# Bank choice and release wait for one of the seven value-projection products in the per-head attention stage

A Trainium2 kernel in raw Bass, reviewed for correctness before it was run.

## The reference

~~~python
import jax, jax.numpy as jnp
from jax import lax
import numpy as np
D_MODEL = 2048
BATCH = 1
SEQ = 512
DEPTH = 1
GLA_HEADS = 4
GLA_KEY_WIDTH = D_MODEL // 2
GLA_VAL_WIDTH = D_MODEL
GLA_DK = GLA_KEY_WIDTH // GLA_HEADS
GLA_DV = GLA_VAL_WIDTH // GLA_HEADS
GLA_GATE_RANK = 16
GLA_GATE_NORMALIZER = 16.0
GLA_CHUNK = 64
CONV_CHANNELS = D_MODEL
CONV_KERNEL = 31
PEER_HEADS = 8
PEER_N_KEYS = 128
PEER_N_EXPERTS = PEER_N_KEYS * PEER_N_KEYS
PEER_DKEY = 256
PEER_HALF = PEER_DKEY // 2
PEER_TOPK = 16
PEER_TOKEN_BLOCK = 128
EPS = 1e-6
IN_SIZES = (GLA_KEY_WIDTH, GLA_KEY_WIDTH, GLA_VAL_WIDTH, GLA_VAL_WIDTH,
            GLA_GATE_RANK, GLA_GATE_RANK, 2 * CONV_CHANNELS, D_MODEL, D_MODEL)
IN_WIDTH = 2 * GLA_KEY_WIDTH + 2 * GLA_VAL_WIDTH + 2 * GLA_GATE_RANK + 2 * CONV_CHANNELS + 2 * D_MODEL
kernel_name = "hybrid_gla_conformer_peer_encoder"
def _rmsnorm(x, g):
    xf = x.astype(jnp.float32)
    y = xf * lax.rsqrt(jnp.mean(xf * xf, axis=-1, keepdims=True) + EPS)
    return (y * g.astype(jnp.float32)).astype(x.dtype)
def _layernorm(x, g, b):
    xf = x.astype(jnp.float32)
    mu = jnp.mean(xf, axis=-1, keepdims=True)
    xc = xf - mu
    y = xc * lax.rsqrt(jnp.mean(xc * xc, axis=-1, keepdims=True) + EPS)
    return (y * g.astype(jnp.float32) + b.astype(jnp.float32)).astype(x.dtype)
def _to_heads(t, n_heads):
    B, S, W = t.shape
    return t.reshape(B, S, n_heads, W // n_heads).transpose(0, 2, 1, 3)
def _gla_scan(q, k, v, log_a, strict):
    B, H, S, dk = q.shape
    dv = v.shape[-1]
    nc = S // GLA_CHUNK
    def chunks(t):
        return jnp.moveaxis(t.reshape(B, H, nc, GLA_CHUNK, t.shape[-1]), 2, 0)
    mask = jnp.tril(jnp.ones((GLA_CHUNK, GLA_CHUNK), bool), -1 if strict else 0)[:, :, None]
    def step(state, inp):
        qc, kc, vc, gc = inp
        b = jnp.cumsum(gc.astype(jnp.float32), axis=2)
        inter = jnp.einsum('bhid,bhde->bhie', qc * jnp.exp(b), state)
        diff = b[:, :, :, None, :] - b[:, :, None, :, :]
        decay = jnp.where(mask, jnp.exp(jnp.where(mask, diff, 0.0)), 0.0)
        scores = jnp.einsum('bhid,bhjd,bhijd->bhij', qc, kc, decay)
        intra = jnp.einsum('bhij,bhje->bhie', scores, vc)
        b_last = b[:, :, -1:, :]
        new_state = (jnp.exp(b_last[:, :, 0, :])[..., None] * state
                     + jnp.einsum('bhjd,bhje->bhde', kc * jnp.exp(b_last - b), vc))
        return new_state, inter + intra
    state0 = jnp.zeros((B, H, dk, dv), jnp.float32)
    _, o = lax.scan(step, state0, (chunks(q), chunks(k), chunks(v), chunks(log_a)))
    return jnp.moveaxis(o, 0, 2).reshape(B, H, S, dv)
def _peer(h, w_q, keys, u_tab, v_tab):
    T, D = h.shape
    def block(hb):
        tb = hb.shape[0]
        q = (hb @ w_q).reshape(tb, PEER_HEADS, 2, PEER_HALF)
        s = jnp.einsum('thcd,hcnd->thcn', q, keys).astype(jnp.float32)
        s_top, i_top = lax.top_k(s, PEER_TOPK)
        cand_s = s_top[:, :, 0, :, None] + s_top[:, :, 1, None, :]
        cand_i = i_top[:, :, 0, :, None] * PEER_N_KEYS + i_top[:, :, 1, None, :]
        cand_s = cand_s.reshape(tb, PEER_HEADS, PEER_TOPK * PEER_TOPK)
        cand_i = cand_i.reshape(tb, PEER_HEADS, PEER_TOPK * PEER_TOPK)
        best_s, best_pos = lax.top_k(cand_s, PEER_TOPK)
        idx = jnp.take_along_axis(cand_i, best_pos, axis=-1)
        gate = jax.nn.softmax(best_s, axis=-1)
        u = jnp.take(u_tab, idx, axis=0)
        act = jax.nn.gelu(jnp.einsum('thkd,td->thk', u, hb).astype(jnp.float32), approximate=False)
        w = (gate * act).astype(hb.dtype)
        return jnp.einsum('thk,thkd->td', w, jnp.take(v_tab, idx, axis=0))
    out = lax.map(block, h.reshape(T // PEER_TOKEN_BLOCK, PEER_TOKEN_BLOCK, D))
    return out.reshape(T, D)
def setup_inputs(seed: int = 0) -> dict:
    key = jax.random.key(seed)
    ks = jax.random.split(key, 24)
    L, D = DEPTH, D_MODEL
    def nrm(k, shape, scale):
        return jax.random.normal(k, shape, jnp.float32) * scale
    return {
        "x": nrm(ks[0], (BATCH, SEQ, D), 1.0),
        "norm1_g": 1.0 + nrm(ks[1], (L, D), 0.02),
        "w_in": nrm(ks[2], (L, D, IN_WIDTH), D ** -0.5),
        "gla_gk_fwd_w": nrm(ks[3], (L, GLA_GATE_RANK, GLA_KEY_WIDTH), GLA_GATE_RANK ** -0.5),
        "gla_gk_fwd_b": nrm(ks[4], (L, GLA_KEY_WIDTH), 0.1),
        "gla_gk_bwd_w": nrm(ks[5], (L, GLA_GATE_RANK, GLA_KEY_WIDTH), GLA_GATE_RANK ** -0.5),
        "gla_gk_bwd_b": nrm(ks[6], (L, GLA_KEY_WIDTH), 0.1),
        "gla_onorm_g": 1.0 + nrm(ks[7], (L, GLA_HEADS, GLA_DV), 0.02),
        "gla_w_o": nrm(ks[8], (L, GLA_VAL_WIDTH, D), GLA_VAL_WIDTH ** -0.5),
        "conv_w": nrm(ks[9], (L, CONV_KERNEL, CONV_CHANNELS), CONV_KERNEL ** -0.5),
        "conv_b": nrm(ks[10], (L, CONV_CHANNELS), 0.01),
        "conv_ln_g": 1.0 + nrm(ks[11], (L, CONV_CHANNELS), 0.02),
        "conv_ln_b": nrm(ks[12], (L, CONV_CHANNELS), 0.01),
        "conv_w_pw2": nrm(ks[13], (L, CONV_CHANNELS, D), CONV_CHANNELS ** -0.5),
        "w_out": nrm(ks[14], (L, D, D), D ** -0.5),
        "norm2_g": 1.0 + nrm(ks[15], (L, D), 0.02),
        "peer_w_q": nrm(ks[16], (L, D, PEER_HEADS * PEER_DKEY), D ** -0.5),
        "peer_keys": nrm(ks[17], (L, PEER_HEADS, 2, PEER_N_KEYS, PEER_HALF), PEER_HALF ** -0.5),
        "peer_u": nrm(ks[18], (L, PEER_N_EXPERTS, D), D ** -0.5),
        "peer_v": nrm(ks[19], (L, PEER_N_EXPERTS, D), PEER_HEADS ** -0.5),
        "final_norm_g": 1.0 + nrm(ks[20], (D,), 0.02),
    }
def reference(x, norm1_g, w_in, gla_gk_fwd_w, gla_gk_fwd_b, gla_gk_bwd_w, gla_gk_bwd_b,
              gla_onorm_g, gla_w_o, conv_w, conv_b, conv_ln_g, conv_ln_b, conv_w_pw2, w_out,
              norm2_g, peer_w_q, peer_keys, peer_u, peer_v, final_norm_g):
    B, S, D = x.shape
    offsets = np.cumsum(IN_SIZES)[:-1].tolist()
    for l in range(DEPTH):
        h = _rmsnorm(x, norm1_g[l])
        proj = h @ w_in[l]
        q, k, v, og, gkf, gkb, glu, ga, gb = jnp.split(proj, offsets, axis=-1)
        qh = _to_heads(q, GLA_HEADS) * (GLA_DK ** -0.5)
        kh = _to_heads(k, GLA_HEADS)
        vh = _to_heads(v, GLA_HEADS)
        log_af = jax.nn.log_sigmoid((gkf @ gla_gk_fwd_w[l] + gla_gk_fwd_b[l]).astype(jnp.float32)) / GLA_GATE_NORMALIZER
        log_ab = jax.nn.log_sigmoid((gkb @ gla_gk_bwd_w[l] + gla_gk_bwd_b[l]).astype(jnp.float32)) / GLA_GATE_NORMALIZER
        o_f = _gla_scan(qh, kh, vh, _to_heads(log_af, GLA_HEADS), False)
        flip = lambda t: jnp.flip(t, axis=2)
        o_b = flip(_gla_scan(flip(qh), flip(kh), flip(vh), flip(_to_heads(log_ab, GLA_HEADS)), True))
        o = (o_f + o_b).transpose(0, 2, 1, 3)
        o = _rmsnorm(o, gla_onorm_g[l])
        o = (o * jax.nn.silu(og.reshape(B, S, GLA_HEADS, GLA_DV))).reshape(B, S, GLA_VAL_WIDTH).astype(x.dtype)
        y_a = o @ gla_w_o[l]
        a_in, a_gate = jnp.split(glu, 2, axis=-1)
        u = a_in * jax.nn.sigmoid(a_gate)
        u = lax.conv_general_dilated(u, conv_w[l][:, None, :], window_strides=(1,),
                                     padding=[(CONV_KERNEL // 2, CONV_KERNEL // 2)],
                                     dimension_numbers=('NWC', 'WIO', 'NWC'),
                                     feature_group_count=CONV_CHANNELS) + conv_b[l]
        u = jax.nn.silu(_layernorm(u, conv_ln_g[l], conv_ln_b[l]))
        y_b = u @ conv_w_pw2[l]
        merged = jax.nn.sigmoid(ga) * y_a + jax.nn.sigmoid(gb) * y_b
        x = x + merged @ w_out[l]
        h2 = _rmsnorm(x, norm2_g[l]).reshape(B * S, D)
        x = x + _peer(h2, peer_w_q[l], peer_keys[l], peer_u[l], peer_v[l]).reshape(B, S, D)
    return _rmsnorm(x, final_norm_g)
_drawn_inputs = setup_inputs
def setup_inputs(seed=0):
    import zlib
    import numpy as np
    out = dict(_drawn_inputs(seed))
    spreads = {}
    factors = {'gla_gk_fwd_b': 3.084,
     'gla_gk_bwd_b': 3.06,
     'gla_onorm_g': 46.358,
     'conv_b': 4.042,
     'conv_ln_g': 40.974,
     'conv_ln_b': 80.518,
     'final_norm_g': 23.715,
     'norm2_g': 15.858}
    for name, (base, spread) in spreads.items():
        noise = np.random.default_rng([zlib.crc32(name.encode()), seed]).standard_normal(out[name].shape)
        drawn = base * np.exp(spread * noise) if base else spread * noise
        out[name] = __import__('jax').numpy.asarray(drawn.astype(out[name].dtype))
    for name, factor in factors.items():
        out[name] = (out[name] * factor).astype(out[name].dtype)
    return out
~~~

## The kernel before

This version passed the check below.

Parts that the change does not touch are left out, as marked.

~~~python
import concourse.bass as bass
from concourse import mybir
from contextlib import ExitStack
import numpy as np
P = 128
F32 = mybir.dt.float32
U32 = mybir.dt.uint32
I32 = mybir.dt.int32
ALU = mybir.AluOpType
ACT = mybir.ActivationFunctionType
AX = mybir.AxisListType
D = 2048
T = 512
KT = D // P
NB = T // P
HEADS = 4
DK = 256
DV = 512
MT = DK // P
RANK = 16
TAPS = 31
PAD = TAPS // 2
EPS = 1e-6
PH = 8
NK = 128
TOP = 16
REF = P // 2
CLAMP = 16.0 * 80.0
LOW = -3.0e38
WQ, WK, WOG, WGLU, WGATE, WGA, WGB = 0, 8, 16, 32, 48, 64, 80
OV, OOG, OGK = 2048, 4096, 6144
R_N1, R_CB, R_LG, R_LB, R_CW = 0, 1, 2, 3, 4
R_GK = R_CW + TAPS
R_N2 = R_GK + 1
R_ON = R_N2 + 1
ROWS = R_ON + 1
# ... lines 37 to 39 left out
GL = P + PAD
KEEP = P - PAD
TN = T1 - PAD
TILE = 2048
RING = 4
QUART = KT // 4
HEAD_TILES = 8
HALF_TILE = TILE // 2
(P1, P2, P5, P6, P3, P7, P4) = range(7)
(E1, E5) = (1, 2)
(U2, C11, C12_PART, C12, U3, C22, C21) = range(1, 8)
PRODUCTS, COPIES, ADDS = 21, 6, 21
SUMS = 16
# ... lines 53 to 71 left out
UNITS = NB * PH
SIDE = 3 * PH
SLOTS = 4
WHOLE_UNITS = 2 * PH + 1
WHOLE = WHOLE_UNITS * TOP
STEPS = UNITS * TOP
BLOCK3 = SIDE * TOP
HALF = D // 2
ROW2 = HALF + D
EXPERTS = NK * NK
PITCH = EXPERTS
SLOTS2 = 5
AHEAD = 6
GROUPS = EXPERTS // 512
# ... lines 86 to 88 left out
TURN_AT = (6, 20, 32, 43, 55, 64, 73, 82, 90)
OG_AT = (4, 7)
OG_AT_FIRST = (6, 9)
IT_AT = (2, 5)
X1_AT = 89
GB_FIRST_AT = (7, 8)
GB_AT = 89
XC_AT, SQUARE_AT = 93, 94
RSTD_AT = 97
PW_AT = 99
# ... lines 99 to 102 left out
FIND_AT = 6
PAIR_UNIT = 2 * PH - 3
FIRST_OF_PAIR, SECOND_OF_PAIR = (0, 3, 6), (7, 12, 13)
EARLY = {0: 3, 1: 4, 2: 5, 3: 6}
BEHIND_HEAD = {1: 2, 2: 4, 3: 5}
# ... lines 108 to 114 left out
DOTS_STEPS = tuple(P + 91 + 5 * g // 3 for g in range(GROUPS))
assert DOTS_STEPS[-1] < WHOLE - 1
COPY_AT = 11
CLOSE_AT = BLOCK3 + 1
COPY3_AT = TOP // 2
PARTS_AT = (1, 2, 4, 5, 7, 8, 9, 10)
EXP_AT = 11
GATE_OUT_AT = 12
SCORES_AT = 13
SUMS_AT, ROOTS_AT, SCALE_AT = 9, 12, 14
QUERY_FROM, QUERY_STEP = 4, 4
# ... lines 126 to 145 left out
def hybrid_block(nc, x, x_t, col_rows, w_in, w_v, w_ga, w_gb, w_gk, gk_f_w, gk_b_w, w_o, w_oq, w_pw2, w_pwq, w_out, norm2_g, w_q,
# ... lines 147 to 150 left out
    with ctx:
        def sb(name, shape, dt=F32):
            return ctx.enter_context(nc.sbuf_tensor(name, shape, dt))
        def sem(name):
            return ctx.enter_context(nc.semaphore(name))
# ... lines 156 to 167 left out
        YB = KT * T
        YB = KT * T
        RU, MG = YB, YB + 2 * SLOTS * D
        SG = MG + 4096
# ... lines 172 to 285 left out
        REST = PH - 1
# ... lines 287 to 340 left out
        ps = [ctx.enter_context(nc.psum_tensor(f"bank{n}", [P, 512], F32)) for n in range(8)]
# ... lines 342 to 366 left out
        z_ln = sem("z_ln")
        z_dif = sem("z_dif")
        z_dec = sem("z_dec")
        z_qk = sem("z_qk")
        w_sum = sem("w_sum")
        summed = sem("summed")
        z_reach = sem("z_reach")
        sc_mm = sem("sc_mm")
        sc_ev = sem("sc_ev")
        sc_done = sem("sc_done")
        o_mm = sem("o_mm")
        o_sum = sem("o_sum")
        o_ms = sem("o_ms")
        o_root = sem("o_root")
        o_added = sem("o_added")
        o_stat = sem("o_stat")
        ot_ev = sem("ot_ev")
        pair = {}
        for name in ("glu0", "m0", "glu1", "ma1", "mb1", "m2"):
            pair[name] = dict(gate=sem(name + "_gate"), sig=sem(name + "_sig"), val=sem(name + "_val"),
                              use=sem(name + "_use"))
        cv0_done = sem("cv0_done")
        cv1_done = sem("cv1_done")
        tap1 = sem("tap1")
        og0 = dict(mm=sem("og0_mm"), sig=sem("og0_sig"), used=sem("og0_used"))
        og1 = dict(mm=sem("og1_mm"), sig=sem("og1_sig"), used=sem("og1_used"))
        ln0, ln1 = ({what: sem(f"ln{n}_{what}")
                     for what in ("sum", "xc", "sq", "ms", "root", "scaled", "act")}
                    for n in range(2))
        ln0["added"] = sem("ln0_added")
        ln1["sq_used"] = sem("ln1_sq_used")
        mg0_done = sem("mg0_done")
        mg0_tr = sem("mg0_tr")
        mg0_ev = sem("mg0_ev")
        mg1_done = sem("mg1_done")
        out0 = dict(mm=sem("out0_mm"), free=sem("out0_free"))
        out1 = dict(mm=sem("out1_mm"), free=sem("out1_free"))
        out2 = dict(mm=sem("out2_mm"), free=sem("out2_free"))
        n2_sum = sem("n2_sum")
        n2_ms = sem("n2_ms")
        n2_root = sem("n2_root")
        n2_h = sem("n2_h")
        n2_tr = sem("n2_tr")
        n2_ev = sem("n2_ev")
        keys_in = sem("keys_in")
        pq_mm = sem("pq_mm")
        pq_ev = sem("pq_ev")
        s_mm = sem("s_mm")
        s_ev = sem("s_ev")
        sm_in = sem("sm_in")
        sm_exp = sem("sm_exp")
        s_free = sem("s_free")
        idx_ready = sem("idx_ready")
        dotted = sem("dotted")
        row_used = sem("row_used")
        act_done = sem("act_done")
        w_ready = sem("w_ready")
        diag1_ready = sem("diag1_ready")
        mix1_free = sem("mix1_free")
        uv_ready = [sem(f"uv_ready{s}") for s in range(SLOTS2)]
        a_ready = [sem(f"a_ready{s}") for s in range(AHEAD)]
        sum_used = sem("sum_used")
        u_mm = sem("u_mm")
        u_ev = sem("u_ev")
        u_out = [sem(f"u_out{n}") for n in range(2)]
        fin_bank = sem("fin_bank")
        fin_part = sem("fin_part")
        fin_sum = sem("fin_sum")
        fin_ms = sem("fin_ms")
        fin_root = sem("fin_root")
        fin_y = sem("fin_y")
        fin_y_act = sem("fin_y_act")
        fin_last = sem("fin_last")
        fin_gain = sem("fin_gain")
        out_done = sem("out_done")
        block = ctx.enter_context(nc.Block())
        x_d = x[0].rearrange("(b p) d -> b p d", p=P)
        out_d = out[0].rearrange("(b p) d -> b p d", p=P)
        def block_of(a, b):
            return a[:, :, bass.ds(b * P, P)]
        def by_tile(a):
            return a.rearrange("p (k j) -> p k j", j=P)
        def slot_all(n):
            return wring[:, (n % RING) * TILE:(n % RING + 1) * TILE]
        def w_tile(n):
            return view(wring, (n % RING) * TILE, KT, P)
        def w_quart(n):
            return view(wring, (n % RING) * TILE, QUART, 512)
        def token_half(t):
            return slice(t * (T // 2), (t + 1) * (T // 2))
        def quarter_of(which, j, t):
            if which == 2:
                return v_tok[:, 2 * t:2 * t + 2, j * (DV // 2):(j + 1) * (DV // 2)]
            return (qT, kT)[which][:, j, token_half(t)]
        def in_bank(which, bank):
            if which == 2:
                return ps[bank][:].rearrange("p (b c) -> p b c", c=DV // 2)
            return ps[bank][:, 0:T // 2]
        SCALES = (DK ** -0.5, 1.0, 1.0)
        def bank_of(which, product):
            return 4 + (7 * which + product + 3) % 4
        def product_count(h, which, product):
            return h * PRODUCTS + (7 * which + product + 1)
        def weight_half(slot, first):
            return wring[:, slot * TILE + first * HALF_TILE:slot * TILE + (first + 1) * HALF_TILE]
        def weight_cols(slot, j):
            return w_quart(slot)[:, :, j * (DV // 2):(j + 1) * (DV // 2)]
        def reached(m, first, count):
            at = m * NB * NB + first
            return reach[:, at:at + (count - 1) * (NB + 1) + 1:NB + 1, :]
        def reach_flat(m, first, count):
            at = m * NB * NB + first
            return reach[:, at:at + count, :].rearrange("p b t -> p (b t)")
        def weight_sums(eng, do, n, set_of, a11, a12, a21, a22):
            s1, s2, s4 = set_of
            do(s1, a21, a22, ALU.add).then_inc(w_sum, 1)
            eng.wait_ge(w_sum, n + 1)
            do(s2, s1, a11, ALU.subtract).then_inc(w_sum, 1)
            eng.wait_ge(w_sum, n + 2)
            do(s4, a12, s2, ALU.subtract).then_inc(w_sum, 1)
            do(a21, a11, a21, ALU.subtract).then_inc(w_sum, 1)
        def column_sums(eng, do, h, which):
            slot = 2 * which
            eng.wait_ge(w_in_slot[slot], 16 * (2 * h + 1))
            eng.wait_ge(w_in_slot[slot + 1], 16 * (2 * h + 1))
            weight_sums(eng, do, h * SUMS + 4 * which, sum_sets[which], weight_half(slot, 0), weight_half(slot, 1),
                        weight_half(slot + 1, 0), weight_half(slot + 1, 1))
        def value_sums(eng, do, h, chunk):
            slot = 2 * chunk
            eng.wait_ge(w_in_slot[slot], 16 * (2 * h + 2))
            eng.wait_ge(w_in_slot[slot + 1], 16 * (2 * h + 2))
            eng.wait_ge(mm, product_count(h, chunk, P3))
            weight_sums(eng, do, h * SUMS + 8 + 4 * chunk,
                        [a.rearrange("p (k c) -> p k c", c=DV // 2) for a in sum_sets[chunk]],
                        weight_cols(slot, 0), weight_cols(slot + 1, 0), weight_cols(slot, 1), weight_cols(slot + 1, 1))
        @block.sync
        def _(sp):
            sp.dma_start(cols[:], col_rows).then_inc(cols_in, 16)
            sp.dma_start(wgk, w_gk).then_inc(wgk_in, 16)
            for c in range(4):
                sp.dma_start(hT[:, 4 * c:4 * c + 4, :], x_t[:, 4 * c:4 * c + 4, :]).then_inc(x_in[c], 16)
            def load(n, i, per, src):
                hold(sp, w_used, i * per + (n + 1), sp_passed)
                sp.dma_start(slot_all(n), src).then_inc(w_in_slot[n % RING], 16)
            def loads(n, i, per, w, at, count):
                for m in range(count):
                    load(n + m, i, per, piece(w, at + m))
            with sp.Fori(0, HEADS) as h:
                loads(0, h, HEAD_TILES, w_in, h * 2 + WQ, 2)
                loads(2, h, HEAD_TILES, w_in, h * 2 + WK, 2)
                for n, quart in enumerate((0, 2, 1, 3)):
                    loads(4 + n, h, HEAD_TILES, w_v, h * 4 + quart, 1)
            def pair_loads(first, w_gate, o_gate, w_val, o_val):
                with sp.Fori(0, KT // 2) as i:
                    loads(first, i, 4, w_gate, i * 2 + o_gate, 2)
                    loads(first + 2, i, 4, w_val, i * 2 + o_val, 2)
            def row_loads(first, w, o):
                with sp.Fori(0, KT // 4) as i:
                    loads(first, i, 4, w, i * 4 + o, 4)
            pair_loads(SB_GLU0, w_in, WGATE, w_in, WGLU)
            row_loads(SB_OG0, w_in, WOG)
            def group_loads(first, w_gate, w_val):
                with sp.Fori(0, KT // 4) as i:
                    loads(first, i, 8, w_gate, i * 4, 4)
                    loads(first + 4, i, 8, w_val, i * 4, 4)
            group_loads(SB_MA0, w_ga, w_oq)
            group_loads(SB_MB0, w_gb, w_pwq)
            row_loads(SB_OUT0, w_out, 0)
            row_loads(SB_WQ0, w_q, 0)
            loads(SB_GLU1, 0, 4, w_in, WGATE, 2)
            loads(SB_GLU1 + 2, 0, 4, w_in, WGLU, 2)
            loads(SB_GB0, 0, 4, w_in, WGB, 4)
            with sp.Fori(0, 2) as i:
                for turn in range(2):
                    first = SB_OG1 + 10 * turn
                    loads(first, i, 20, w_in, i * 8 + (WOG + 4 * turn), 4)
                    loads(first + 4, i, 20, w_in, i * 4 + (WGB + 4 + 2 * turn), 2)
                    loads(first + 6, i, 20, w_in, i * 4 + (WGATE + 2 + 2 * turn), 2)
                    loads(first + 8, i, 20, w_in, i * 4 + (WGLU + 2 + 2 * turn), 2)
            with sp.Fori(0, 3) as j:
                for a in range(2):
                    loads(SB_MA1 + 4 * a, j, 12, w_in, j * 4 + (WGA + 2 * a), 2)
                    loads(SB_MA1 + 4 * a + 2, j, 12, w_o, j * 4 + 2 * a, 2)
                loads(SB_MA1 + 8, j, 12, w_in, j * 2 + (WGATE + 10), 2)
                loads(SB_MA1 + 10, j, 12, w_in, j * 2 + (WGLU + 10), 2)
            for a in range(2):
                loads(SB_MA1_LAST + 4 * a, 0, 8, w_in, WGA + 12 + 2 * a, 2)
                loads(SB_MA1_LAST + 4 * a + 2, 0, 8, w_o, 12 + 2 * a, 2)
            loads(SB_GB1, 0, 4, w_in, WGB + 12, 4)
            row_loads(SB_PW1, w_pw2, 0)
            row_loads(SB_OUT1, w_out, 0)
            row_loads(SB_WQ1, w_q, 0)
            pair_loads(SB_MA2, w_in, WGA, w_o, 0)
            pair_loads(SB_MB2, w_in, WGB, w_pw2, 0)
            row_loads(SB_OUT2, w_out, 0)
            loads(SB_WQ2, 0, 0, w_q, 0, 4)
            with sp.Fori(0, GROUPS // 2) as i:
                loads(SB_U2, i, 4, u2_tiles, i * 4, 4)
            loads(SB_WQ18, 0, 0, w_q, 4, 12)
            for b in range(NB - 1):
                sp.wait_ge(fin_y, b + 1)
# ... lines 568 to 576 left out
        def _(pool):
            G = nc.gpsimd
# ... lines 579 to 624 left out
        def _(act):
            A = nc.scalar.activation
# ... lines 627 to 633 left out
            with act.Fori(0, HEADS) as h:
                act.dma_start(gkw[0:RANK, :], gk_f_w[0][:, bass.ds(h * DK, DK)]).then_inc(gkw_in, 16)
                act.dma_start(gkw[32:32 + RANK, :], gk_b_w[0][:, bass.ds(h * DK, DK)]).then_inc(gkw_in, 16)
                def copy_out(which, product, j, t):
                    act.wait_ge(mm, product_count(h, which, product))
                    A(quarter_of(which, j, t), in_bank(which, bank_of(which, product)), ACT.Copy, scale=SCALES[which])\
                        .then_inc(copied, 1)
                for which in range(2):
                    copy_out(which, P1, 0, 0)
                    copy_out(which, P5, 1, 1)
                for u in range(4):
# ... lines 645 to 651 left out
                    A(t_abs, t_abs, ACT.Ln, bias=1.0).then_inc(z_ln, 1)
                    act.wait_ge(z_dif, h * 4 + (u + 1))
                    A(t_e, t_d, ACT.Exp, scale=1.0 / 16 if fwd else -1.0 / 16).then_inc(z_dec, 1)
                    A(dec[:, u, 0:3], dif[:, 0:3], ACT.Exp, scale=1.0 / 16).then_inc(z_dec, 1)
# ... lines 656 to 792 left out
            def beside(s):
                for j in range(8):
# ... lines 795 to 799 left out
                    og_at = OG_AT if j else OG_AT_FIRST
                    if j < 4 and r + 1 in og_at:
                        og1_silu(j, og_at.index(r + 1))
                    if j < 4 and r == og_at[1]:
                        mb1_gates(2 + j)
                    if j >= 4 and r + 1 in IT_AT:
                        ma1_gates(2 * (j - 4) + IT_AT.index(r + 1))
                if s == X1_AT:
# ... lines 808 to 839 left out
                if s == NORM1_AT + 3:
                    norm2_out(1)
                if 0 <= s - QUERY1_AT < 2 * PH and (s - QUERY1_AT) % 2 == 0:
                    h = (s - QUERY1_AT) // 2
                    queries_out(PH + h, h % 2, 1, qh1)
                    scores_out(PH + h, h % 2, 1, lambda c: s_1[:, c, h:h + 1, :])
                U, k = s // TOP, s % TOP
                if U == PAIR_UNIT:
                    for n, (start, exp_at, close) in enumerate((FIRST_OF_PAIR, SECOND_OF_PAIR)):
                        if k == exp_at:
                            exponentials(U + 1 + n, 1, work_1)
                elif PH - 1 <= U < SIDE - 1 and U != PAIR_UNIT + 1 and k == EXP_AT:
                    exponentials(U + 1, 1, work_1 if U + 1 < 2 * PH else work_2)
                if s + 1 in M2_STEPS:
# ... lines 854 to 872 left out
                for head, at in ((2 * PH + 1, QUERY17_AT), (2 * PH + 2, QUERY18_AT)):
                    if s == at:
                        queries_out(head, 0, NB2, qh2)
                if WHOLE_UNITS <= U < SIDE - 2 and k == SCORES_AT - 1:
                    queries_out(U + 2, 0, NB2, qh2)
                if s == QUERY18_AT or (2 * PH - 1 <= U < SIDE - 2 and U != 2 * PH and k == SCORES_AT):
                    head = 2 * PH + 2 if s == QUERY18_AT else U + 2
                    act.wait_ge(s_free, head)
# ... lines 881 to 938 left out
        def _(dve):
            V = nc.vector
# ... lines 941 to 987 left out
            for h in range(HEADS):
                chain.enter()
                def add_product(which, n, product, other, to):
                    dve.wait_ge(mm, product_count(h, which, product))
                    V.scalar_tensor_tensor(quarter_of(which, *to), in_bank(which, bank_of(which, product)), SCALES[which],
                                           quarter_of(which, *other), ALU.mult, ALU.add).then_inc(summed, 1)
                    dve.wait_ge(summed, h * ADDS + (7 * which + n))
# ... lines 995 to 998 left out
                def add_first(which):
                    dve.wait_ge(copied, h * COPIES + (2 * which + E1))
                    add_product(which, U2, P6, (0, 0), (1, 0))
                    add_product(which, C11, P2, (0, 0), (0, 0))
                def add_rest(which):
                    dve.wait_ge(copied, h * COPIES + (2 * which + E5))
                    add_quarter(which, C12_PART, (1, 0), (0, 1), (1, 1))
                    add_product(which, C12, P3, (0, 1), (0, 1))
                    add_product(which, U3, P7, (1, 0), (1, 0))
                    add_quarter(which, C22, (1, 0), (1, 1), (1, 1))
                    add_product(which, C21, P4, (1, 0), (1, 0))
# ... lines 1010 to 1019 left out
                for u in range(4):
# ... lines 1021 to 1036 left out
                    chain.step(V.tensor_tensor(dif[:, 0:3], dif[:, 0:3], src[:, 1:4, REF], ALU.add))
                    V.tensor_scalar(t_d, t_d, CLAMP, -CLAMP, ALU.min, ALU.max).then_inc(z_dif, 1)
                    dve.wait_ge(z_dec, h * 12 + (3 * u + 3))
                    if d == 0:
# ... lines 1041 to 1343 left out
            def beside(s):
                for j in range(8):
                    r, steps = s - TURN_AT[j], TURN_AT[j + 1] - TURN_AT[j]
                    og_at = OG_AT if j else OG_AT_FIRST
                    if j < 4 and r in og_at:
                        og1_scale(j, og_at.index(r))
                    if j >= 4 and r in IT_AT:
                        ma1_merge(2 * (j - 4) + IT_AT.index(r))
                    if 0 <= r < steps:
# ... lines 1353 to 1454 left out
            for U in range(UNITS):
                topk = []
                head = U - (PH - 1)
                if U == PAIR_UNIT:
                    topk = [parts_beside(topk_1(head + n), start, close)
                            for n, (start, exp_at, close) in enumerate((FIRST_OF_PAIR, SECOND_OF_PAIR))]
                elif U >= 2 * PH and U < SIDE - 1:
                    topk = [parts_at(PARTS_AT, topk_2(head - PH))]
                elif PH - 1 <= U < 2 * PH and U != PAIR_UNIT + 1:
                    topk = [parts_beside(topk_1(head) if head < PH else topk_2(0), 1 if head else FIND_AT)]
                for k in range(TOP):
# ... lines 1466 to 1484 left out
                    for part in topk:
                        part(k)
                    if U < UNITS - 1 and k == (COPY_AT if U < SIDE else COPY3_AT):
                        indices(U + 1)
                    if s < WHOLE and not takes:
                        add_row(s)
            end = STEPS - 1
# ... lines 1492 to 1517 left out
        def _(pe):
            M = nc.tensor.matmul
# ... lines 1520 to 1539 left out
                    last = M(ps[1][0:32 + RANK, :], wgk[:, k, :], hT[:, k, :], start=k == 0, stop=k == KT - 1)
                last.then_inc(glow_mm, 1)
            pe.wait_ge(wgk_gain, 1)
            gate_ranks(0)
            gate_ranks(1)
            for n in range(4):
                square_sum(n)
            square_sum(4).then_inc(n1_mm, 1)
            gate_ranks(2)
            gate_ranks(3)
            def project(slot, act_in, bank, lo=0, hi=T, at=0, normed=None):
                for k in range(KT):
                    if normed:
                        pe.wait_ge(normed, k + 1)
                    last = M(ps[bank][:, at:at + hi - lo], w_tile(slot)[:, k, :], act_in[:, k, lo:hi],
                             start=k == 0, stop=k == KT - 1)
                    if k == 0:
                        last.then_inc(w_used, 1)
                return last
            def scores(h, j):
                def part(bank, lo, hi, d, moving):
                    for m in range(MT):
                        last = M(ps[bank][:, lo:hi], km[:, d, m, j * P:j * P + P], moving(m),
                                 start=m == 0, stop=m == MT - 1)
                    return last
                part(j, j * P, T, 0, lambda m: reach_flat(m, NB * j + j, NB - j))
                if j:
                    part(j, 0, j * P, 1, lambda m: reach_flat(m, NB * j, j))
                pe.wait_ge(summed, h * ADDS + (14 + (U2, C12, U3, C21)[j]))
                part(4 + j, 0, P, 1, lambda m: q_back[:, m, j * P:j * P + P]).then_inc(sc_mm, 1)
            def heads_sum(h):
                pe.wait_ge(o_added, h + 1)
                M(ps[6][:], ones_d, sq_o[:, 0, :], start=True, stop=True).then_inc(o_stat, 1)
            halves = hT[:, 0:KT // 2, :], hT[:, KT // 2:KT, :]
            def seven(which, waits, weights, sums, product):
                first = []
                for n, (w, tokens) in enumerate((
                        (weights[0], halves[0][:, :, token_half(0)]), (weights[1], halves[1][:, :, token_half(0)]),
                        (sums[0], h_1), (sums[1], h_2), (sums[2], halves[1][:, :, token_half(1)]),
                        (weights[2], h_3), (weights[3], h_4))):
                    waits(n)
                    first.append(product(w, tokens, bank_of(which, n), n))
                return first
            for h in range(HEADS):
                def half_product(weights, act_in, bank, n, normed=False):
                    for k in range(KT // 2):
                        if normed and n < 2:
                            pe.wait_ge(n1_done, n * (KT // 2) + k + 1)
                        last = M(ps[bank][:, 0:T // 2], weights[:, k * P:(k + 1) * P], act_in[:, k, :],
                                 start=k == 0, stop=k == KT // 2 - 1)
                        if k == 0:
                            first = last
                    last.then_inc(mm, 1)
                    return first
                def v_product(weights, act_in, bank, n):
                    for b in range(2):
                        for k in range(KT // 2):
                            if b == 0 and k % QUART == 0 and n < 2:
                                tile_ready(4 + n + 2 * (k // QUART), h, HEAD_TILES)
                            elif b == 0 and k % QUART == 0 and n != P4:
                                pe.wait_ge(w_sum, h * SUMS + (8 + k + (n - 1)))
                            last = M(ps[bank][:, b * (DV // 2):(b + 1) * (DV // 2)], act_in[:, k, b * P:b * P + P],
                                     weights[k // QUART][:, k % QUART, :], start=k == 0, stop=k == KT // 2 - 1)
                            if (b, k) == ((0, 0) if n == P1 else (1, QUART)):
                                freed = last
                    last.then_inc(mm, 1)
                    return freed
                def copied_by(which, n):
                    pe.wait_ge(copied, h * COPIES + (2 * which + n))
                def added_by(which, n):
                    pe.wait_ge(summed, h * ADDS + (7 * which + n))
                def columns_wait(which, n):
                    if n in (P1, P4):
                        tile_ready(2 * which + n // P4, h, HEAD_TILES)
                    elif n != P2:
                        pe.wait_ge(w_sum, h * SUMS + (4 * which + n - 1))
                    if h == 0 and n >= 2 and n != P3:
                        pe.wait_ge(n1_done, KT + (1, 2, 0, 3, 4)[n - 2])
                    if n == P3:
                        copied_by(which, E1)
                    if n == P7:
                        added_by(which, C11)
                    if n == P4:
                        copied_by(which, E5)
                def q_wait(n):
                    columns_wait(0, n)
                    if h and n == P2:
                        heads_sum(h - 1)
                    if h and n == P6:
                        pe.wait_ge(o_ms, h)
                def k_wait(n):
                    columns_wait(1, n)
                    if n < 4:
                        added_by(0, (U2, C12, U3, C21)[n])
                def v_wait(n):
                    if n < 4:
                        added_by(1, (U2, C12, U3, C21)[n])
                    if n == P3:
                        copied_by(2, E1)
                    if n == P7:
                        added_by(2, C11)
                    if n == P4:
                        copied_by(2, E5)
                first = seven(0, q_wait, (weight_half(0, 0), weight_half(0, 1), weight_half(1, 0), weight_half(1, 1)),
                              sum_sets[0], lambda *to: half_product(*to, normed=h == 0))
                if h:
                    first[P1].then_inc(w_used, 1)
                first[P4].then_inc(w_used, 1)
                first = seven(1, k_wait, (weight_half(2, 0), weight_half(2, 1), weight_half(3, 0), weight_half(3, 1)),
                              sum_sets[1], half_product)
                first[P1].then_inc(w_used, 1)
                first[P4].then_inc(w_used, 1)
                pe.wait_ge(gkw_in, h * 32 + 32)
                pe.wait_ge(glow_done, 2)
                if h:
                    pe.wait_ge(ot_ev, h * 4)
                for u in range(4):
                    rank = slice(32 * (u // 2), 32 * (u // 2) + RANK)
                    M(ps[u][:], gkw[rank, (u % 2) * P:(u % 2) * P + P], glow[rank, :],
                      start=True, stop=True).then_inc(z_mm, 1)
                first = seven(2, v_wait, [[weight_cols(n, j), weight_cols(n + 2, j)] for n, j in
                                          ((0, 0), (1, 0), (0, 1), (1, 1))],
                              [[sum_sets[n][i].rearrange("p (k c) -> p k c", c=DV // 2) for n in range(2)]
                               for i in range(3)], v_product)
                first[P1].then_inc(w_used, 1)
                first[P4].then_inc(w_used, 3)
                pe.wait_ge(z_qk, h * 4 + 4)
                pe.wait_ge(z_reach, h * 4 + 4)
                for j in range(NB):
                    scores(h, j)
                for e in range(NB):
                    for j in range(NB):
                        if e == 0:
                            pe.wait_ge(sc_done, h * 4 + (j + 1))
                        last = M(ps[e][:], v_tok[:, j, e * P:e * P + P], pair_w[:, j, :],
                                 start=j == 0, stop=j == NB - 1)
                    last.then_inc(o_mm, 1)
            heads_sum(HEADS - 1)
            def two_tiles(first, i, per, act_in, bank, lo, hi):
                for m in range(2):
                    tile_ready(first + m, i, per)
                    last = project(first + m, act_in, bank, lo, hi, m * (hi - lo))
                return last
            def pairs(name, first, val_in, lo, hi, base=0):
                p = pair[name]
                with pe.Fori(0, KT // 4) as i:
                    for m in range(2):
                        pe.wait_ge(p["use"], i * 2 + (base + m + 1))
                        two_tiles(first + 4 * m, i, 8, hT, 4 + 2 * m, lo, hi).then_inc(p["gate"], 1)
                        two_tiles(first + 4 * m + 2, i, 8, val_in, 5 + 2 * m, lo, hi).then_inc(p["val"], 1)
            pairs("glu0", SB_GLU0, hT, 0, GL)
            for n in range(8):
                if n == 4:
                    pe.wait_ge(pair["glu0"]["use"], 2 + 8)
                two_tiles(SB_OG0 + 2 * n, None, 0, hT, n, 0, P).then_inc(og0["mm"], 1)
            pe.wait_ge(og0["used"], 1)
            pe.wait_ge(ln0["added"], 1)
            M(ps[0][:, 0:P], ones_d, sq0[:, 0, :], start=True, stop=True).then_inc(ln0["sum"], 1)
            def columns(first, i, per, tokens, bank):
                for s in range(4):
                    tile_ready(first + s, i, per)
                    for k in range(QUART):
                        kk = s * QUART + k
                        last = M(ps[bank][:], tokens[:, kk, 0:P], w_quart(s)[:, k, :],
                                 start=kk == 0, stop=kk == KT - 1)
                        if k == 0:
                            last.then_inc(w_used, 1)
                return last
            def groups0(first, val_in, base):
                p = pair["m0"]
                for n in range(4):
                    m = n % 2
                    pe.wait_ge(p["use"], base + n + 1)
                    columns(first + 8 * n, None, 0, hT, 4 + 2 * m).then_inc(p["gate"], 1)
                    columns(first + 8 * n + 4, None, 0, val_in, 5 + 2 * m).then_inc(p["val"], 1)
                    if base + n == 0:
                        pe.wait_ge(ln0["added"], 2)
                        M(ps[1][:, 0:P], ones_d, sq0[:, 0, :], start=True, stop=True).then_inc(ln0["sum"], 1)
            pe.wait_ge(og0["used"], 8)
            groups0(SB_MA0, oT, 0)
            pe.wait_ge(ln0["act"], KT)
            groups0(SB_MB0, cv, 4)
            def merged_turn(g):
                pe.wait_ge(mg0_done, g + 1)
                for q in range(4):
                    last = nc.tensor.transpose(ps[2 + g][:, q * P:q * P + P], mg0[:, g, q * P:q * P + P], ident[:])
                last.then_inc(mg0_tr, 1)
            for g in range(4):
                merged_turn(g)
            def project_out(i, first, lhs, nb, bank0, out, ready=None):
                for g in range(2):
                    for s in range(4):
                        tile_ready(first + 4 * g + s, i, 8)
                        if ready:
                            pe.wait_ge(ready, s + 1)
                        for k in range(QUART):
                            kk = s * QUART + k
                            for b in range(nb):
                                if kk == 0:
                                    pe.wait_ge(out["free"], i * (2 * nb) + (g * nb + b + 1))
                                last = M(ps[bank0 + g * nb + b][:], lhs(kk, b), w_quart(s)[:, k, :],
                                         start=kk == 0, stop=kk == KT - 1)
                                if k == 0 and b == 0:
                                    last.then_inc(w_used, 1)
                                if kk == KT - 1:
# ... lines 1745 to 1891 left out
            def dot_group(first, i, per, m, count):
                pe.wait_ge(u_ev, count)
                for t in range(2):
                    tile_ready(first + t, i, per)
                    for k in range(QUART):
                        kk = t * QUART + k
                        for b in range(NB2):
                            last = M(ps[4 + 2 * m + b][:], h2T2[:, kk, b * P:b * P + P], w_quart(first + t)[:, k, :],
                                     start=kk == 0, stop=kk == KT // 2 - 1)
                            if k == 0 and b == 0:
                                last.then_inc(w_used, 1)
                last.then_inc(u_mm, 1)
# ... lines 1904 to 1954 left out
_INS = ["x", "x_t", "col_rows", "w_in", "w_v", "w_ga", "w_gb", "w_gk", "gla_gk_fwd_w", "gla_gk_bwd_w",
# ... lines 1956 to 1990 left out
def kernel(**inputs):
# ... lines 1992 to 1998 left out
    for name in _INS:
        a = np.ascontiguousarray(inputs[name])
        arrays["in_" + name] = a
        args.append(nc.dram_tensor("in_" + name, a.shape, mb.dt.from_np(a.dtype), kind="ExternalInput").ap())
    dots = nc.dram_tensor("dots", (NB2 * P, PITCH), mb.dt.float32, kind="Internal").ap()
    a = np.ascontiguousarray(inputs["final_norm_g"])
    arrays["in_final_norm_g"] = a
    final_g = nc.dram_tensor("in_final_norm_g", a.shape, mb.dt.from_np(a.dtype), kind="ExternalInput").ap()
    out = nc.dram_tensor("out_0", (1, T, D), mb.dt.float32, kind="ExternalOutput").ap()
# ... lines 2008 to 2011 left out
~~~

## The change

The value projection of each head is built from seven block products that rotate through PSUM banks 4 to 7. The product P7 had to wait until the vector engine had drained P2 from the same bank. The change sends P7 to bank 2, which held the gate logits of the third gate block, and lets the tensor engine start it once that block's decay differences are formed (`z_dif`). This should remove a tensor-engine stall behind the vector engine's additions.

~~~diff
--- before.py
+++ after.py
@@ -463,8 +463,10 @@
                 return ps[bank][:].rearrange("p (b c) -> p b c", c=DV // 2)
             return ps[bank][:, 0:T // 2]
         SCALES = (DK ** -0.5, 1.0, 1.0)
         def bank_of(which, product):
+            if which == 2 and product == P7:
+                return 2
             return 4 + (7 * which + product + 3) % 4
         def product_count(h, which, product):
             return h * PRODUCTS + (7 * which + product + 1)
         def weight_half(slot, first):
@@ -1636,9 +1638,9 @@
                         added_by(1, (U2, C12, U3, C21)[n])
                     if n == P3:
                         copied_by(2, E1)
                     if n == P7:
-                        added_by(2, C11)
+                        pe.wait_ge(z_dif, h * 4 + 3)
                     if n == P4:
                         copied_by(2, E5)
                 first = seven(0, q_wait, (weight_half(0, 0), weight_half(0, 1), weight_half(1, 0), weight_half(1, 1)),
                               sum_sets[0], lambda *to: half_product(*to, normed=h == 0))
~~~

## The check

The check is the build for the chip, then a run in the instruction-level simulator with its race detector on. The run must end, and the outputs must be finite and agree with the reference within bounds. The ways it can end:

A. it passes
B. a data race: two accesses to the same memory (SBUF, PSUM or DRAM) that nothing orders, a PSUM bank conflict among them
C. a semaphore race: a wait that different increments can meet, or an increment or clear that is not ordered with a wait and can change what the wait sees
D. deadlock or hang: instructions wait on each other for ever, whether the build finds the cycle, the simulator stops, or the run times out
E. NaN or inf turns up in an output or on the way
F. wrong values: finite, but they differ from the reference by more than the check allows
G. a read of memory that was never written or still holds another tile's data, or an access out of bounds
H. the build refuses the kernel: no space, an operand or instruction that the hardware rules do not allow, or a check of the builder such as low-precision accumulation
I. the chip stops the program with an error

## The review, before the run

**Bank arithmetic.** With `P1, P2, P5, P6, P3, P7, P4 = 0..6`, `4 + (7 * which + product + 3) % 4` gives, for `which == 2`, banks 5, 6, 7, 4, 5, 6, 7. P7 therefore shared bank 6 with P2, and `added_by(2, C11)` covered P2's read. P7 now uses bank 2. Both `v_product` and `add_product` go through `bank_of`, so writer and reader agree on the bank.

**Bank 2 before P7.** The gate matmul `M(ps[u][:], gkw[...], glow[...])` with u = 2 fills it. ScalarE and VectorE should consume it on the way to `t_d`, whose instruction increments `z_dif`. There is one increment per u, four per head, so `h * 4 + 3` is exactly u = 2. The logits feed the differences, so their reads should be finished by then. The lines that read them are not shown, but the dependence makes this safe.

**Dropped C11 wait.** Bank 6 is next written by `part(4 + 2, ...)`. That sits behind `summed >= h * ADDS + 14 + U3` = 19, past C11's 16. This is safe.

**P7's operands.** The weights are the rewritten `a21`. `v_product` waits for `w_sum` at `8 + k + (n - 1)`, which is 12 and 16 for k = 0 and 4, so both chunks are complete. This is unchanged.

**Other P-waits.** P3 reuses bank 5 after E1, and P4 reuses bank 7 after E5. Neither is touched.

**Deadlock.** All four gate matmuls are issued before the value products, so `z_dif` for u = 2 can arrive without P7. The exception would be the vector engine running `add_rest(2)` before that point. The change gains time only if C11 comes after it, so a cycle is unlikely.

**Accumulation flags.** The two column halves of bank 2 are accumulated one after the other, each with its own `start`. This matches the other banks.

**Bank 2 after P7: the doubtful place.** The reader is `add_product(which, U3, P7, (1, 0), (1, 0))` on VectorE, which raises `summed` to `h * 21 + 19`. The next writer is `scores(h, 2)`, whose first act is `part(j, j * P, T, 0, ...)` into `ps[2]`, followed by `part(j, 0, j * P, 1, ...)` into the same bank. Only after both comes `pe.wait_ge(summed, h * ADDS + (14 + (U2, C12, U3, C21)[j]))`.

That wait was placed to guard bank `4 + j`. For j = 2 it asks for U3, but after bank 2 has already been rewritten.

The waits passed earlier are `z_qk >= h*4+4`, `z_reach >= h*4+4`, and from `scores(h, 1)` `summed >= h*21 + 18`, which is C12. C12 is the addition immediately before U3 in `add_rest`. When C12 completes, VectorE turns to U3 and reads 512 columns of bank 2. TensorE meanwhile does two 128-column matmuls into bank 5 and then starts on bank 2. Nothing orders U3's read before that write.

Only one thing could save it: `add_rest(2)` standing before the last `z_qk` or `z_reach` increment in VectorE's program. The relevant lines are hidden. However, the per-j sequence `(U2, C12, U3, C21)` exists to let scores run alongside these additions. It would be redundant if they had all finished before `z_qk`. The motive for the change also puts C11 after u = 2, with the rest later still.

Bank 3 would have been covered, since `scores(h, 3)` follows the U3 wait; bank 2 is one step too early. The Trainium skill's PSUM page says TensorE writing and VectorE reading one bank and quadrant together is a collision, so the overlap is a fault on the chip as well as a source of wrong `v_tok`.

**Least trusted:** `part(2, ...)` in `scores` against the U3 read of bank 2.

A 0.15, B 0.77, C 0.01, D 0.03, E 0.005, F 0.02, G 0.005, H 0.005, I 0.005.

Forecast: B

## The result

The version failed with a data race.

~~~text
PsumBankConflict: PSUM bank conflict (core 0): PE WRITE(bank2) and the earlier DVE READ(bank2) both use PSUM bank 2, partitions 0-31, and nothing orders them: the earlier instruction is DVE instruction #114 and engine PE is only synchronized with DVE instructions through #113. Two engines may not access one 2048-byte PSUM bank within the same 32-partition quadrant at the same time, reads included and whether or not their bytes overlap (here partitions 0-127 on DVE and 0-127 on PE): the bank is one single-ported RAM per partition and the hardware does not arbitrate. On trn2 the NEFF runs to completion and NRT reports TRAINIUM_NC_ERROR_TYPE_PSUM_COLLISION (NRT_EXEC_COMPLETED_WITH_ERR, code 1004), a colliding read can return corrupted data and a colliding Activation or DVE write is mostly dropped; measured for every pairing of a PE write, an Activation read or write and a DVE read or write in one block, clean across quadrants and across banks. Order the two with a semaphore wait, or put them on different banks. (neuron-cc's scheduler fences such pairs, in a pass concourse does not run; Tile serializes the accesses to each PSUM bank.)
Prior Instruction I-8808 : DVE TensorScalarPtr wait:S[mm]>=20 out=[dt.float32@arena_c_set+2304:[[30604, 128], [512, 2], [1, 256]]] in=[dt.float32@bank2_set:[[512, 128], [1, 512]], 1, dt.float32@arena_c_set+2304:[[30604, 128], [512, 2], [1, 256]]] op0=AluOpType.mult reverse0=False op1=AluOpType.add reverse1=False apply_transpose=False is_tensor_scalar_addr=False is_scalar_tensor_tensor=True is_tensor_tensor_scan=False negate_second_output=False  update:S[summed]++1
Current Instruction I-16497 :  PE Matmult out=[dt.float32@bank2_set+256:[[512, 128], [1, 256]]] in=[dt.float32@arena_c_set+5376:[[30604, 128], [1, 256]], dt.float32@arena_c_set+9472:[[30604, 128], [1, 128]]] start_tensor_calc=True stop_tensor_calc=False tile_size=(128, 128) tile_position=(0, 0) 
~~~

## The repair

A later version passed the same check. Against the failing version:

~~~diff
--- before.py
+++ after.py
@@ -1558,22 +1558,22 @@
                     if k == 0:
                         last.then_inc(w_used, 1)
                 return last
             def scores(h, j):
                 def part(bank, lo, hi, d, moving):
                     for m in range(MT):
                         last = M(ps[bank][:, lo:hi], km[:, d, m, j * P:j * P + P], moving(m),
                                  start=m == 0, stop=m == MT - 1)
                     return last
+                pe.wait_ge(summed, h * ADDS + (14 + (U2, C12, U3, C21)[j]))
                 part(j, j * P, T, 0, lambda m: reach_flat(m, NB * j + j, NB - j))
                 if j:
                     part(j, 0, j * P, 1, lambda m: reach_flat(m, NB * j, j))
-                pe.wait_ge(summed, h * ADDS + (14 + (U2, C12, U3, C21)[j]))
                 part(4 + j, 0, P, 1, lambda m: q_back[:, m, j * P:j * P + P]).then_inc(sc_mm, 1)
             def heads_sum(h):
                 pe.wait_ge(o_added, h + 1)
                 M(ps[6][:], ones_d, sq_o[:, 0, :], start=True, stop=True).then_inc(o_stat, 1)
             halves = hT[:, 0:KT // 2, :], hT[:, KT // 2:KT, :]
             def seven(which, waits, weights, sums, product):
                 first = []
                 for n, (w, tokens) in enumerate((
                         (weights[0], halves[0][:, :, token_half(0)]), (weights[1], halves[1][:, :, token_half(0)]),
~~~

## Which parts matter

Each of these was run through the same check:

- only the part of the repair at lines 1567 to 1567 (from `part(j, j * P, T, 0, lambda m: reach_flat(m, NB * j + j, NB - j))`) of the failing version: passed the check
- only the part of the repair at lines 1570 to 1570 (from `pe.wait_ge(summed, h * ADDS + (14 + (U2, C12, U3, C21)[j]))`) of the failing version: failed with a data race, as before

## Why

The change moves the value product P7 into PSUM bank 2 (`if which == 2 and product == P7: return 2`). The wait in front of P7 orders it after the bank's old contents, the gate logits. What follows P7 in bank 2 was not re-ordered to match.

P7 is read from its bank by one VectorE addition, `add_product(which, U3, P7, (1, 0), (1, 0))`. With `which` = 2 it reads all 512 columns of the bank and raises `summed` to `h * 21 + 14 + 5`, that is `h * 21 + 19`.

The next TensorE writer of bank 2 is `scores(h, 2)`. Its order in the failing version is:

1. `part(j, j * P, T, 0, ...)`, which writes `ps[2]` columns 256 to 511.
2. `part(j, 0, j * P, 1, ...)`, which writes columns 0 to 255.
3. `pe.wait_ge(summed, h * ADDS + (14 + (U2, C12, U3, C21)[j]))`, which asks for 19, exactly the U3 addition.
4. `part(4 + j, ...)`, which writes bank 6.

Before the change the value products lived only in banks 4 to 7, so a wait in front of `part(4 + j, ...)` was enough. With P7 in bank 2 the right value is awaited two `part` calls too late. The last `summed` wait that TensorE has passed by then is the one in `scores(h, 1)`. It asks for 14 + C12 = 18, one short of U3.

The message fits this. The DVE instruction waits for `S[mm]>=20`. `product_count(0, 2, P7)` is 14 + 5 + 1 = 20, so it is the U3 addition of head 0. It reads 512 columns of bank 2. The PE instruction writes 256 columns at `bank2_set+256` with `start_tensor_calc=True`, which is the first matmul of step 1 for j = 2. PE is synchronised with DVE through #113, while U3 is #114. That one-short gap agrees with C12 standing just before U3 in `add_rest`, although the message does not name #113. The waits on `z_qk` and `z_reach` evidently do not cover U3 either.

The repair moves the `summed` wait to the top of `scores`. The part runs settle which half matters. Inserting the wait before the first `part` passes on its own. Deleting the old wait, without the insertion, fails with a data race as before. Once the early wait is there, the later one asks for a value already reached, so deleting it is only tidying.

This is a cure and not a silencing. U3's increment fires when the read completes, and TensorE may not write bank 2 until it has been seen.

The inserted line acts for all four j, but the new conflict exists only for j = 2, since banks 0, 1 and 3 hold no value product. A wait placed early only for j = 2 should be enough (not run). Putting P7 in bank 3 behind `z_dif >= h * 4 + 4` should also be covered, because `scores(h, 3)` follows the U3 wait of `scores(h, 2)` (not run).

The evidence does not settle how much of the saved stall the early wait gives back. The new wait in front of P7, `pe.wait_ge(z_dif, h * 4 + 3)`, stands unchanged in the passing version, so the check accepts it.

## On a chip

It can do harm on a chip when the two accesses overlap. The Trainium skill's PSUM page says that a TensorE write and a VectorE read of one bank and quadrant at once raise a collision error, with the run ending in status 1004 and wrong data read. By the code, a score written before U3 reads would also replace P7's sums and spoil `v_tok`.

## The review in hindsight

The review was right in letter and in place. The deciding step was to look past the line that was changed to the next writer of the new bank: "Only after both comes `pe.wait_ge(summed, ...)`". It then counted that the wait already passed, 18 for C12, is one less than the 19 that U3 raises. The tool's pair is the one it named, U3's read of bank 2 against `part(2, ...)`.

It kept back some chance for a pass because `z_qk` and `z_reach` are raised in lines left out. Its argument from the per-j sequence, that those additions may run alongside the scores, agrees with the message, by which nothing orders U3's read before the score write of bank 2. Its remark that bank 3 would have been covered remains not run.

## What to carry to other kernels

When a result is moved to another PSUM bank, check both ends of its stay: the last reader of the bank's old contents before the write, and the next writer after the new reader. A wait that was placed for one bank does not hold back writes that stand before it in its engine's program, so see whether the new bank is written before that wait. The right semaphore value awaited after the write does not order that write. Under the PSUM page's rule, a TensorE write must be ordered with a VectorE read of the same bank and quadrant even when the columns differ.
